# Scheduling of the row moves through E, timing of the post-mix gain row, and SBUF placement of the statistics buffer

A Trainium2 kernel in raw Bass, reviewed for correctness before it was run.

## The reference

~~~python
import jax, jax.numpy as jnp
from jax import lax
import numpy as np
import math
D_MODEL = 2048
BATCH = 1
SEQ = 256
DEPTH = 1
CHUNK = 64
Q_BLOCK = 128
N_MIXERS = 3
RMS_EPS = 1e-6
SB_HEADS = 16
SB_HEAD_DIM = D_MODEL // SB_HEADS
HG_HEADS = 16
HG_KEY_DIM = D_MODEL // HG_HEADS
HG_VAL_DIM = D_MODEL // HG_HEADS
HG_WIDTH = HG_HEADS * HG_KEY_DIM
MLA_HEADS = 16
MLA_NOPE = 128
MLA_ROPE = 64
MLA_V = 128
MLA_Q_RANK = 768
MLA_KV_RANK = 512
ROPE_THETA = 10000.0
D_FF = 4 * D_MODEL
def _n_layers_of(m):
    return len(range(m, DEPTH, N_MIXERS))
def rms_norm(x, g):
    xf = x.astype(jnp.float32)
    y = xf * lax.rsqrt(jnp.mean(xf * xf, axis=-1, keepdims=True) + RMS_EPS)
    return (y * g.astype(jnp.float32)).astype(x.dtype)
def _sweep_query_blocks(block_fn, queries):
    B, S = queries[0].shape[:2]
    nb = S // Q_BLOCK
    blocked = tuple(a.reshape(B, nb, Q_BLOCK, *a.shape[2:]).swapaxes(0, 1) for a in queries)
    starts = jnp.arange(nb, dtype=jnp.int32) * Q_BLOCK
    out = lax.map(lambda xs: block_fn(xs[0], *xs[1]), (starts, blocked))
    return out.swapaxes(0, 1).reshape(B, S, *out.shape[3:])
def stick_breaking_mixer(h, w_qkv, w_o):
    B, S, _ = h.shape
    qkv = h @ w_qkv
    q, k, v = [a.reshape(B, S, SB_HEADS, SB_HEAD_DIM) for a in jnp.split(qkv, 3, axis=-1)]
    key_idx = jnp.arange(S)
    scale = SB_HEAD_DIM ** -0.5
    def block(q0, qb):
        z = jnp.einsum('bqhd,bkhd->bhqk', qb, k).astype(jnp.float32) * scale
        t = q0 + jnp.arange(Q_BLOCK)
        mask = key_idx[None, :] < t[:, None]
        log_one_minus = jnp.where(mask, -jax.nn.softplus(z), 0.0)
        after = lax.cumsum(log_one_minus, axis=3, reverse=True) - log_one_minus
        A = jnp.where(mask, jnp.exp(jax.nn.log_sigmoid(z) + after), 0.0)
        return jnp.einsum('bhqk,bkhd->bqhd', A.astype(v.dtype), v)
    o = _sweep_query_blocks(block, (q,))
    return o.reshape(B, S, SB_HEADS * SB_HEAD_DIM) @ w_o
def hgrn2_mixer(h, w_in, g_norm, w_o, lb):
    B, S, _ = h.shape
    N = S // CHUNK
    proj = h @ w_in
    q, fz, i, g = jnp.split(proj, [HG_WIDTH, 2 * HG_WIDTH, 2 * HG_WIDTH + HG_HEADS * HG_VAL_DIM], axis=-1)
    fz = fz.astype(jnp.float32)
    log_f = jnp.logaddexp(jnp.log(lb), jnp.log1p(-lb) + jax.nn.log_sigmoid(fz))
    k = (1.0 - lb) * jax.nn.sigmoid(-fz)
    def to_chunks(a, d):
        return a.astype(jnp.float32).reshape(B, N, CHUNK, HG_HEADS, d).transpose(1, 0, 3, 2, 4)
    xs = (to_chunks(q, HG_KEY_DIM), to_chunks(k, HG_KEY_DIM),
          to_chunks(i, HG_VAL_DIM), to_chunks(log_f, HG_KEY_DIM))
    causal = jnp.tril(jnp.ones((CHUNK, CHUNK), dtype=bool))[None, None, :, :, None]
    def step(state, chunk):
        qc, kc, vc, lfc = chunk
        b = jnp.cumsum(lfc, axis=2)
        b_last = b[:, :, -1:, :]
        o_inter = jnp.einsum('bhtc,bhcv->bhtv', qc * jnp.exp(b), state)
        diff = jnp.where(causal, b[:, :, :, None, :] - b[:, :, None, :, :], -jnp.inf)
        scores = jnp.einsum('bhtc,bhsc,bhtsc->bhts', qc, kc, jnp.exp(diff))
        o_intra = jnp.einsum('bhts,bhsv->bhtv', scores, vc)
        new_state = (jnp.exp(b_last[:, :, 0, :])[..., None] * state
                     + jnp.einsum('bhsc,bhsv->bhcv', kc * jnp.exp(b_last - b), vc))
        return new_state, o_inter + o_intra
    state0 = jnp.zeros((B, HG_HEADS, HG_KEY_DIM, HG_VAL_DIM), jnp.float32)
    _, o = lax.scan(step, state0, xs)
    o = o.transpose(1, 0, 3, 2, 4).reshape(B, S, HG_HEADS, HG_VAL_DIM)
    o = o * lax.rsqrt(jnp.mean(o * o, axis=-1, keepdims=True) + RMS_EPS) * g_norm.astype(jnp.float32)
    o = o.reshape(B, S, HG_HEADS * HG_VAL_DIM) * jax.nn.silu(g.astype(jnp.float32))
    return o.astype(h.dtype) @ w_o
def _rope_cos_sin(positions):
    inv_freq = ROPE_THETA ** (-jnp.arange(0, MLA_ROPE, 2, dtype=jnp.float32) / MLA_ROPE)
    ang = positions.astype(jnp.float32)[..., None] * inv_freq
    return jnp.cos(ang), jnp.sin(ang)
def _apply_rope(x, cos, sin):
    x1, x2 = jnp.split(x.astype(jnp.float32), 2, axis=-1)
    return jnp.concatenate([x1 * cos - x2 * sin, x1 * sin + x2 * cos], axis=-1).astype(x.dtype)
def mla_mixer(h, positions, w_dkv, q_norm, kv_norm, w_uq, w_ukv, w_o):
    B, S, _ = h.shape
    c_q, c_kv, k_pe = jnp.split(h @ w_dkv, [MLA_Q_RANK, MLA_Q_RANK + MLA_KV_RANK], axis=-1)
    c_q = rms_norm(c_q, q_norm)
    c_kv = rms_norm(c_kv, kv_norm)
    q = (c_q @ w_uq).reshape(B, S, MLA_HEADS, MLA_NOPE + MLA_ROPE)
    q_nope, q_pe = q[..., :MLA_NOPE], q[..., MLA_NOPE:]
    kv = (c_kv @ w_ukv).reshape(B, S, MLA_HEADS, MLA_NOPE + MLA_V)
    k_nope, v = kv[..., :MLA_NOPE], kv[..., MLA_NOPE:]
    cos, sin = _rope_cos_sin(positions)
    q_pe = _apply_rope(q_pe, cos[:, :, None, :], sin[:, :, None, :])
    k_pe = _apply_rope(k_pe, cos, sin)
    key_chunk = jnp.arange(S) // CHUNK
    scale = (MLA_NOPE + MLA_ROPE) ** -0.5
    def block(q0, qn, qp):
        s = (jnp.einsum('bqhd,bkhd->bhqk', qn, k_nope)
             + jnp.einsum('bqhr,bkr->bhqk', qp, k_pe)).astype(jnp.float32) * scale
        q_chunk = (q0 + jnp.arange(Q_BLOCK)) // CHUNK
        mask = key_chunk[None, :] <= q_chunk[:, None]
        p = jax.nn.softmax(jnp.where(mask, s, -jnp.inf), axis=-1)
        return jnp.einsum('bhqk,bkhd->bqhd', p.astype(v.dtype), v)
    o = _sweep_query_blocks(block, (q_nope, q_pe))
    return o.reshape(B, S, MLA_HEADS * MLA_V) @ w_o
def sq_relu_mlp(h, w1, w2):
    return jnp.square(jax.nn.relu(h @ w1)) @ w2
def first_inputs(seed: int = 0) -> dict:
    key = jax.random.key(seed)
    ks = jax.random.split(key, 20)
    n_sb, n_hg, n_mla = _n_layers_of(0), _n_layers_of(1), _n_layers_of(2)
    def w(k, shape, fan_in):
        return jax.random.normal(k, shape, jnp.float32) * (fan_in ** -0.5)
    def gain(k, shape):
        return 1.0 + 0.02 * jax.random.normal(k, shape, jnp.float32)
    return {
        "x": jax.random.normal(ks[0], (BATCH, SEQ, D_MODEL), jnp.float32),
        "positions": jnp.broadcast_to(jnp.arange(SEQ, dtype=jnp.int32), (BATCH, SEQ)),
        "norm_mix": gain(ks[1], (DEPTH, D_MODEL)),
        "norm_mlp": gain(ks[2], (DEPTH, D_MODEL)),
        "final_norm": gain(ks[3], (D_MODEL,)),
        "sb_w_qkv": w(ks[4], (n_sb, D_MODEL, 3 * SB_HEADS * SB_HEAD_DIM), D_MODEL),
        "sb_w_o": w(ks[5], (n_sb, SB_HEADS * SB_HEAD_DIM, D_MODEL), SB_HEADS * SB_HEAD_DIM),
        "hg_w_in": w(ks[6], (n_hg, D_MODEL, 3 * HG_WIDTH + HG_HEADS * HG_VAL_DIM), D_MODEL),
        "hg_lb_logits": 0.5 * jax.random.normal(ks[7], (DEPTH, HG_WIDTH), jnp.float32),
        "hg_g_norm": gain(ks[8], (n_hg, HG_VAL_DIM)),
        "hg_w_o": w(ks[9], (n_hg, HG_HEADS * HG_VAL_DIM, D_MODEL), HG_HEADS * HG_VAL_DIM),
        "mla_w_dkv": w(ks[10], (n_mla, D_MODEL, MLA_Q_RANK + MLA_KV_RANK + MLA_ROPE), D_MODEL),
        "mla_q_norm": gain(ks[11], (n_mla, MLA_Q_RANK)),
        "mla_kv_norm": gain(ks[12], (n_mla, MLA_KV_RANK)),
        "mla_w_uq": w(ks[13], (n_mla, MLA_Q_RANK, MLA_HEADS * (MLA_NOPE + MLA_ROPE)), MLA_Q_RANK),
        "mla_w_ukv": w(ks[14], (n_mla, MLA_KV_RANK, MLA_HEADS * (MLA_NOPE + MLA_V)), MLA_KV_RANK),
        "mla_w_o": w(ks[15], (n_mla, MLA_HEADS * MLA_V, D_MODEL), MLA_HEADS * MLA_V),
        "mlp_w1": w(ks[16], (DEPTH, D_MODEL, D_FF), D_MODEL),
        "mlp_w2": w(ks[17], (DEPTH, D_FF, D_MODEL), D_FF),
    }
def first_block(x, positions, norm_mix, norm_mlp, final_norm, sb_w_qkv, sb_w_o, hg_w_in,
              hg_lb_logits, hg_g_norm, hg_w_o, mla_w_dkv, mla_q_norm, mla_kv_norm,
              mla_w_uq, mla_w_ukv, mla_w_o, mlp_w1, mlp_w2):
    p_lb = jax.nn.softmax(hg_lb_logits.astype(jnp.float32), axis=0)
    lb_all = jnp.cumsum(p_lb, axis=0) - p_lb[0]
    h = x
    for i in range(DEPTH):
        m, j = i % N_MIXERS, i // N_MIXERS
        a = rms_norm(h, norm_mix[i])
        if m == 0:
            y = stick_breaking_mixer(a, sb_w_qkv[j], sb_w_o[j])
        elif m == 1:
            y = hgrn2_mixer(a, hg_w_in[j], hg_g_norm[j], hg_w_o[j], lb_all[i])
        else:
            y = mla_mixer(a, positions, mla_w_dkv[j], mla_q_norm[j], mla_kv_norm[j],
                          mla_w_uq[j], mla_w_ukv[j], mla_w_o[j])
        h = h + y
        h = h + sq_relu_mlp(rms_norm(h, norm_mlp[i]), mlp_w1[i], mlp_w2[i])
    return rms_norm(h, final_norm)
LEFT_CHUNKS = 8
BAND = LEFT_CHUNKS + 1
MIX_WIDTH = D_MODEL
ATTN_WIDTH = MIX_WIDTH // 2
POOL_WIDTH = MIX_WIDTH - ATTN_WIDTH
HEAD_DIM = 128
N_HEADS = ATTN_WIDTH // HEAD_DIM
REL_CLIP = 128
POOL_WINDOWS = (2, 4, 8, 16)
N_POOL_GROUPS = len(POOL_WINDOWS)
POOL_GROUP = POOL_WIDTH // N_POOL_GROUPS
IN_WIDTH = 3 * ATTN_WIDTH + POOL_WIDTH
D_FF_2 = 5632
CONV_WIDTH = 3
NORM_EPS = 1e-6
def rms_norm_2(x, g):
    xf = x.astype(jnp.float32)
    y = xf * lax.rsqrt(jnp.mean(xf * xf, axis=-1, keepdims=True) + NORM_EPS)
    return (y * g.astype(jnp.float32)).astype(x.dtype)
def _band_bias_index():
    q_pos = np.arange(CHUNK) + LEFT_CHUNKS * CHUNK
    k_pos = np.arange(BAND * CHUNK)
    rel = np.clip(q_pos[:, None] - k_pos[None, :], -REL_CLIP, REL_CLIP)
    return (rel + REL_CLIP).astype(np.int32)
def chunked_attention(q, k, v, rel_bias):
    B, S, H, Dh = q.shape
    N = S // CHUNK
    qc = q.reshape(B, N, CHUNK, H, Dh)
    pad = ((0, 0), (LEFT_CHUNKS * CHUNK, 0), (0, 0), (0, 0))
    kc = jnp.pad(k, pad).reshape(B, N + LEFT_CHUNKS, CHUNK, H, Dh)
    vc = jnp.pad(v, pad).reshape(B, N + LEFT_CHUNKS, CHUNK, H, Dh)
    scale = 1.0 / math.sqrt(Dh)
    scores = jnp.concatenate(
        [jnp.einsum('bnqhd,bnkhd->bnhqk', qc, kc[:, j:j + N],
                    preferred_element_type=jnp.float32) for j in range(BAND)],
        axis=-1) * scale
    bias = rel_bias.astype(jnp.float32)[:, _band_bias_index()]
    scores = scores + bias[None, None]
    key_chunk = np.repeat(np.arange(BAND), CHUNK)
    valid = (jnp.arange(N)[:, None] + key_chunk[None, :]) >= LEFT_CHUNKS
    scores = jnp.where(valid[None, :, None, None, :], scores, jnp.float32(-1e30))
    probs = jax.nn.softmax(scores, axis=-1).astype(v.dtype)
    out = 0.0
    for j in range(BAND):
        out = out + jnp.einsum('bnhqk,bnkhd->bnqhd',
                               probs[..., j * CHUNK:(j + 1) * CHUNK], vc[:, j:j + N])
    return out.reshape(B, S, H, Dh)
def multiscale_pool(u, pool_w, pool_scale):
    B, S, _ = u.shape
    uf = u.astype(jnp.float32)
    cs = jnp.cumsum(uf, axis=1)
    pos_count = jnp.arange(1, S + 1, dtype=jnp.float32)
    groups = []
    for g, w in enumerate(POOL_WINDOWS):
        sl = slice(g * POOL_GROUP, (g + 1) * POOL_GROUP)
        csg = cs[..., sl]
        shifted = jnp.pad(csg, ((0, 0), (w, 0), (0, 0)))[:, :S]
        count = jnp.minimum(pos_count, jnp.float32(w))[None, :, None]
        groups.append((csg - shifted) / count - uf[..., sl])
    pooled = jnp.stack(groups, axis=2).astype(u.dtype)
    mixed = jnp.einsum('bsgc,gcd->bsgd', pooled, pool_w).reshape(B, S, POOL_WIDTH)
    return mixed * pool_scale
def causal_dwconv(u, conv_w, conv_b):
    S = u.shape[1]
    up = jnp.pad(u, ((0, 0), (CONV_WIDTH - 1, 0), (0, 0)))
    out = conv_b
    for t in range(CONV_WIDTH):
        out = out + up[:, t:t + S] * conv_w[t]
    return out
def second_inputs(seed: int = 0) -> dict:
    key = jax.random.key(seed)
    ks = jax.random.split(key, 16)
    f32 = jnp.float32
    nrm = lambda k, shape, s: jax.random.normal(k, shape, f32) * s
    gain = lambda k, n: 1.0 + 0.02 * jax.random.normal(k, (DEPTH, n), f32)
    return {
        "x": nrm(ks[0], (BATCH, SEQ, D_MODEL), 1.0),
        "pre_mix_g": gain(ks[1], D_MODEL),
        "w_in": nrm(ks[2], (DEPTH, D_MODEL, IN_WIDTH), D_MODEL ** -0.5),
        "rel_bias": nrm(ks[3], (DEPTH, N_HEADS, 2 * REL_CLIP + 1), 0.1),
        "pool_w": nrm(ks[4], (DEPTH, N_POOL_GROUPS, POOL_GROUP, POOL_GROUP), POOL_GROUP ** -0.5),
        "pool_scale": gain(ks[5], POOL_WIDTH),
        "w_o": nrm(ks[6], (DEPTH, MIX_WIDTH, D_MODEL), MIX_WIDTH ** -0.5),
        "post_mix_g": gain(ks[7], D_MODEL),
        "pre_ffn_g": gain(ks[8], D_MODEL),
        "w_up": nrm(ks[9], (DEPTH, D_MODEL, 2 * D_FF_2), D_MODEL ** -0.5),
        "conv_w": nrm(ks[10], (DEPTH, CONV_WIDTH, 2 * D_FF_2), CONV_WIDTH ** -0.5),
        "conv_b": nrm(ks[11], (DEPTH, 2 * D_FF_2), 0.01),
        "w_down": nrm(ks[12], (DEPTH, D_FF_2, D_MODEL), D_FF_2 ** -0.5),
        "post_ffn_g": gain(ks[13], D_MODEL),
    }
def second_block(x, pre_mix_g, w_in, rel_bias, pool_w, pool_scale, w_o, post_mix_g,
              pre_ffn_g, w_up, conv_w, conv_b, w_down, post_ffn_g):
    B, S, _ = x.shape
    for l in range(DEPTH):
        h = rms_norm_2(x, pre_mix_g[l])
        z = h @ w_in[l]
        q = z[..., :ATTN_WIDTH].reshape(B, S, N_HEADS, HEAD_DIM)
        k = z[..., ATTN_WIDTH:2 * ATTN_WIDTH].reshape(B, S, N_HEADS, HEAD_DIM)
        v = z[..., 2 * ATTN_WIDTH:3 * ATTN_WIDTH].reshape(B, S, N_HEADS, HEAD_DIM)
        u = z[..., 3 * ATTN_WIDTH:]
        a = chunked_attention(q, k, v, rel_bias[l]).reshape(B, S, ATTN_WIDTH)
        p = multiscale_pool(u, pool_w[l], pool_scale[l])
        m = jnp.concatenate([a, p], axis=-1) @ w_o[l]
        x = x + rms_norm_2(m, post_mix_g[l])
        h = rms_norm_2(x, pre_ffn_g[l])
        up = causal_dwconv(h @ w_up[l], conv_w[l], conv_b[l])
        y = (jax.nn.gelu(up[..., :D_FF_2], approximate=True) * up[..., D_FF_2:]) @ w_down[l]
        x = x + rms_norm_2(y, post_ffn_g[l])
    return x
def setup_inputs(seed=0):
    out = dict(first_inputs(seed))
    for name, value in second_inputs(seed + 1).items():
        if name != "x":
            out[name + "_2"] = value
    return out
def reference(
    x, positions, norm_mix, norm_mlp, final_norm, sb_w_qkv, sb_w_o, hg_w_in, hg_lb_logits,
    hg_g_norm, hg_w_o, mla_w_dkv, mla_q_norm, mla_kv_norm, mla_w_uq, mla_w_ukv, mla_w_o, mlp_w1,
    mlp_w2, pre_mix_g_2, w_in_2, rel_bias_2, pool_w_2, pool_scale_2, w_o_2, post_mix_g_2,
    pre_ffn_g_2, w_up_2, conv_w_2, conv_b_2, w_down_2, post_ffn_g_2,
):
    x = first_block(
        x, positions, norm_mix, norm_mlp, final_norm, sb_w_qkv, sb_w_o, hg_w_in, hg_lb_logits,
        hg_g_norm, hg_w_o, mla_w_dkv, mla_q_norm, mla_kv_norm, mla_w_uq, mla_w_ukv, mla_w_o,
        mlp_w1, mlp_w2,
    )
    return second_block(
        x, pre_mix_g_2, w_in_2, rel_bias_2, pool_w_2, pool_scale_2, w_o_2, post_mix_g_2,
        pre_ffn_g_2, w_up_2, conv_w_2, conv_b_2, w_down_2, post_ffn_g_2,
    )
_drawn_inputs = setup_inputs
def setup_inputs(seed=0):
    import zlib
    import numpy as np
    out = dict(_drawn_inputs(seed))
    spreads = {}
    factors = {'norm_mix': 3.372,
     'norm_mlp': 2.848,
     'pre_mix_g_2': 3.315,
     'rel_bias_2': 4.647,
     'pool_scale_2': 3.78,
     'post_mix_g_2': 3.456,
     'pre_ffn_g_2': 3.311,
     'conv_b_2': 6.974,
     'post_ffn_g_2': 4.804}
    for name, (base, spread) in spreads.items():
        noise = np.random.default_rng([zlib.crc32(name.encode()), seed]).standard_normal(out[name].shape)
        drawn = base * np.exp(spread * noise) if base else spread * noise
        out[name] = __import__('jax').numpy.asarray(drawn.astype(out[name].dtype))
    for name, factor in factors.items():
        out[name] = (out[name] * factor).astype(out[name].dtype)
    return out
~~~

## The kernel before

This version failed with a data race:

~~~text
RaceCondition: Single-core race (core 0)
WRITE(E) without proper synchronization with prior op READ(E) which is DVE instruction #202, but this WRITE is only synchronized with DVE instructions through #199. The current op is SDMA packets on HWDGE queue of SP (qSPDynamicHW) engines 0,1,2,3,4,5,6,7,8,9,10,11,12,13,14,15 (#198 on engine 0).
Prior Instruction I-5903 : DVE StreamTranspose wait:S[s_rows_moved]>=64 out=[dt.float32@T1_set:[[1024, 128], [1, 1024]]] in=[dt.float32@E_set:[[1536, 128], [32, 4], [128, 8], [1, 32]]]  update:S[s_blocks_turned]++1
Current Instruction I-404 :  SP DMACopy wait:S[s_rows_passed]>=64 out=[dt.float32@E_set:[[1536, 32], [128, 8], [1, 128]]] in=[dt.float32@passed_rows_set+131072:[[512, 32], [16384, 8], [1, 128]]] queue=qSPDynamicHW mode=Copy oob_is_err=True cce_op=AluOpType.bypass single_packet=False ant_dge_precooked=True  update:S[s_rows_moved]+=16
~~~

Parts that the change does not touch are left out, as marked.

~~~python
import concourse.bass as bass
from concourse import mybir
from contextlib import ExitStack
F32 = mybir.dt.float32
F32R = mybir.dt.float32r
ALU = mybir.AluOpType
ACT = mybir.ActivationFunctionType
MAX_X = mybir.AxisListType.X
KT = 16
TOK = 256
STRIP = 512
NRAW = 6
NW = 5
LEAD = NW - 1
HELD = 5
EPS = 1e-6
QSCALE = 128.0 ** -0.5
WINDOWS = (2, 4, 8, 16)
BLOCKS = ((0, 0), (0, 1), (1, 1))
SPANS = ((slice(0, 128), 0), (slice(128, 384), 4))
ALL8 = tuple(range(8))
class Plan:
# ... lines 23 to 31 left out
    def step(self, kind, **kw):
        self.steps.append(dict(kind=kind, **kw))
        return self.steps[-1]
    def after(self, i, job, ahead=False):
        jobs = self.later_steps.setdefault(i, [])
        jobs.insert(0 if ahead else len(jobs), job)
    def later(self, n, job):
        self.after(self.at + n, job)
def plan_program(sem):
    p = Plan(sem)
    step, done, after, later = p.step, p.done, p.after, p.later
    free = {n: [] for n in ("QK1", "T0", "T1", "E", "zs", "set0", "set1", "set2", "mT", "qk0", "qk1", "v0", "v1", "A0", "A1")}
    st = {}
# ... lines 45 to 65 left out
    def strip(w, col, ks, mov, tiles, evac, koff=0):
        first = len(p.pieces)
        strips[0] += 1
        for n, kp in enumerate(ks):
            src = (w, "rows", kp * 256, col)
            p.pieces.append(dict(src=src, shape=2, mov=mov, kt=2 * (kp - koff), tiles=tiles, kind="N", first=n == 0,
                                 last=n == len(ks) - 1, evac=evac, early=None, strip=strips[0]))
        return first
    def strip_pair(w, s4, ks, tail, mov, tiles, evacs, koff=0):
        first, n = len(p.pieces), len(ks) - tail
        for i in range(2):
            strip(w, (s4 + i) * STRIP, ks, mov, tiles, evacs[i], koff)
        a, b = p.pieces[first:first + len(ks)], p.pieces[first + len(ks):]
        p.pieces[first:] = a[:n] + b[:n] + a[n:] + b[n:]
        return first
    def squares(n, buf, need, odd="T1"):
        name = odd if n % 2 else "E"
        sq, half = done("sq_squared"), done("sq_halved")
        quart = done("sq_quartered") if n else None
        total = done("sq_total")
        step("squares", n=n, src=buf, buf=name, need=need, free=list(free[name]), zs_free=list(free["zs"]),
             sq=sq, half=half, quart=quart, total=total, before=st.get("total") if n else None)
        free[name] = [total]
        st["total"] = total
    def rms(name, col):
        s = side_set()
        total, mean, root = done("rms_total"), done("rms_mean"), done("rms_root")
        rec, sq, prod = done("rms_rec"), done("rms_rec"), done("rms_rec")
        r, scaled = done("rms_r"), done("rms_r")
        step("rms", set=s, col=col, need=st["total"], free=list(free[f"set{s}"]), ones=ones0,
             total=total, mean=mean, root=root, rec=rec, sq=sq, prod=prod, r=r, scaled=scaled)
        free["zs"], free[f"set{s}"] = [total], [mean]
        st[name + "c"] = scaled
    def row_squares(n, need, gained=False):
        sq = [done("row_squared") for t in range(2)]
        step("row_squares", n=n, need=need, gained=gained, t0_free=list(free["T0"]), done=sq)
        free["T0"], st["rows_sq"] = [sq[1]], sq[1]
        return sq
    def row_norm(squared=False, into=None):
        total, mean, root = done("row_total"), done("rms_mean"), done("rms_root")
        rec, sq, prod, r = done("rms_rec"), done("rms_rec"), done("rms_rec"), done("rms_r")
        square = done("rms_r") if squared else None
        step("row_norm", need=st["rows_sq"], total=total, mean=mean, root=root, rec=rec, sq=sq, prod=prod, r=r, into=into, square=square)
        if squared:
            st["r2sq"] = square
        if into:
            st[into] = r
    def row_pair():
        total, mean = done("row_total", 2), done("rms_mean", 2)
        first = dict(root=done("rms_root"), rec=done("rms_rec"), sq=done("rms_rec"), prod=done("rms_rec"), r=done("rms_r"))
        square, moved, mean2 = done("rms_moved"), done("rms_moved"), done("rms_mean")
        second = dict(root=done("rms_root"), rec=done("rms_rec"), sq=done("rms_rec"), prod=done("rms_rec"), r=done("rms_r"))
        both, scaled = done("rms_r"), done("rms_r")
        step("row_pair", need=st["rows_sq"], total=total, mean=mean, first=first,
             square=square, moved=moved, mean2=mean2, second=second, both=both, scaled=scaled)
        st["r3c"], st["r4c"] = first["r"], scaled
    def turn(n, gain_name, need):
        s = side_set()
        turned = [done("rows_turned") for i in range(3)]
        hi = [done("tile_hi") for j in range(4)]
        lo = [done("tile_lo") for j in range(4)]
        step("turn", n=n, set=s, gain=gain_name, tiles=(0, 1, 2, 3), need=[*need, ident, *free[f"set{s}"]], added=None,
             turned=turned, hi=hi, lo=lo)
        free[f"set{s}"] = [lo[3]]
        tile_hl[4 * n:4 * n + 4] = lo
    def move_rows(n, gain_name, need):
        moved = done("rows_moved", 4 * 16)
        step("move_rows", n=n, need=need, free=list(free["E"]), passed=done("rows_passed", 32), done=moved)
        def turn_blocks():
            turned = done("blocks_turned")
            hi = [done("tile_hi") for j in range(4)]
            lo = [done("tile_lo") for j in range(4)]
            step("turn_blocks", n=n, gain=gain_name, need=[moved, *free["T1"]], turned=turned, hi=hi, lo=lo)
            free["E"], free["T1"] = [turned], [lo[3]]
            tile_hl[4 * n:4 * n + 4] = lo
        later(3 if n == 3 else 4, turn_blocks)
    def trip(s, k, n, how, col, need, landed_to):
        if st.get("landing"):
            st["landing"].append(lambda: trip(s, k, n, how, col, need, landed_to))
            return
        st["landing"] = [lambda: landed_to(moved)]
        staged = [done("rows_staged") for t in range(2)]
        squared = [done("rows_squared_up") for t in range(2)] if how == "relu" else None
        passed, moved = done("strip_passed", 32), done("strip_moved", 4 * 16)
        step("stage_rows", n=n, set=s, mm=k, how=how, col=col, need=need, t0_free=list(free["T0"]), staged=staged, squared=squared,
             passed=passed, held=st.get(("trip", n % 2)))
        st["trip", n % 2] = moved
        free[f"set{s}"] = [staged[1]]
        free["T0"] = [moved]
        def back():
            step("land_rows", n=n, passed=passed, done=moved)
            later(2, landed)
        def landed():
            first, *others = st["landing"]
            st["landing"] = []
            first()
            for job in others:
                job()
        later(2, back)
    trips = [0]
    def next_trip():
        trips[0] += 1
        return trips[0] - 1
    def common(s, k, need=()):
        copied, summed = done("low_copied"), done("low_added")
        kw = dict(set=s, mm=k, zs_free=list(free["zs"]), copied=copied, t1_free=list(need), summed=summed)
        free["zs"], free[f"set{s}"] = [summed], [summed]
        return summed, kw
    def evac_qk(which, g, col, rname):
        n = next_trip()
        def f(s, k):
            def landed(moved):
                turned = done("qk_turned")
                step("turn_strip", to="qk", g=g, which=which, need=[moved, *free[f"qk{g % 2}"], *(free["QK1"] if g == 1 else [])],
                     done=turned)
                free["T0"] = [turned]
                st["k" if which else "q", g] = turned
            def go():
                trip(s, k, n, "copy", col, [st[rname]], landed)
            if rname in st:
                go()
            else:
                later(6, go)
        return f
    def evac_v(g, blk):
        def f(s, k):
            d = done("v_scaled", 2)
            step("scale_v", g=g, blk=blk, set=s, mm=k, need=[st["r1c" if blk == 1 else "r4c"], *free[f"v{g % 2}"]], done=d)
            free[f"set{s}"] = [d]
            st["v", g] = d
        return f
    def sb_scores(g):
        def f():
            s = side_set()
            mm, z, ab, ex, ln = done("sb_mm"), done("sb_act"), done("sb_act"), done("sb_act"), done("sb_act")
            soft, cut = done("sb_soft"), done("past_kept", 2)
            step("sb_scores", g=g, set=s, need=[st["q", g], st["k", g], *free[f"set{s}"]], zs_free=list(free["zs"]),
                 e_free=list(free["E"]), mm=mm, z=z, ab=ab, ex=ex, ln=ln, soft=soft, cut=cut)
# ... lines 204 to 237 left out
    for j in range(4):
        after(6 + j, lambda j=j: squares(j, ("xT", j), [tx[2 * j], tx[2 * j + 1]], "QK1"))
    after(13, lambda: rms("r1", "a"))
    after(first["k", 0] + 6, lambda: step("ready_exp"))
    for g in range(4):
        at = first["v", g] + (0 if g else 2)
        after(at + 4, sb_scores(g))
        after(at + 11, sb_weights(g))
        after(at + 15, values(g, 1))
    def evac_rows(s4, gain_name=None, scaled=False, more=None):
        def f(s, k):
            added = [done("rows_added") for t in range(2)]
            step("add_products", s4=s4, set=s, mm=k, x_rows=x_rows[-1], factor=st["r2sq"] if scaled else None, done=added)
            free[f"set{s}"] = [added[1]]
            if gain_name == "mlp":
                row_squares(s4, added)
                move_rows(s4, "mlp", added)
            if gain_name == "pre2":
                sq = row_squares(s4, added)
                def gained():
# ... lines 258 to 261 left out
                    if s4 < 3:
                        move_rows(s4, "pre2", g)
                    else:
                        later(2, lambda: turn(s4, "pre2", g))
                later(1, gained)
            if more:
# ... lines 268 to 294 left out
    for c, n in enumerate((6, 5, 5)):
        for j in range(n):
            i = strip("mlp_w1", (at + j) * STRIP, ALL8, "aHL", tile_hl, evac_relu(4 * j))
            if at + j == 0:
                after(i + 3, lambda: row_norm(squared=True))
        for s4 in range(4):
            i = strip("mlp_w2", s4 * STRIP, tuple(range(2 * at, 2 * (at + n))), "hid1", hid_tiles,
                      evac_rows(s4, "pre2" if c == 2 else None, True, load_bias if c == 2 and s4 == 3 else None),
                      koff=2 * at)
            if c == 1 and s4 == 0:
                after(i, final_row)
        at += n
    def norm_x(q):
# ... lines 308 to 313 left out
    def evac_pool(u):
        n = next_trip()
        def f(s, k):
            def landed(moved):
# ... lines 318 to 321 left out
                for i in range(2 * u + 2):
                    rounds.append((done("win_added"), done("win_copied")))
                step("windows", u=u, turned=turned, w_free=list(free["qk1"]), rounds=rounds)
                last = list(rounds[-1])
                free["E"], free["qk1"] = last, last
                later(5 if u == 0 else 8, lambda: means(last))
            def means(last):
                m = [(done("mean_tail"), done("mean_head"), done("mean_head")) for j in range(2)]
# ... lines 330 to 337 left out
    def evac_mix(j):
# ... lines 339 to 345 left out
        return f
    first2 = {}
    u0 = strip("w_in_2", 3072, ALL8, "aHL", tile_hl, evac_pool(0))
    strip("w_in_2", 3072 + STRIP, ALL8, "aHL", tile_hl, evac_pool(1))
    def pool_piece(j):
        p.pieces.append(dict(src=("pool_w_2", "groups", 2 * j, 0), shape=4, mov="oHL2", kt=4 * j, tiles=pool_tiles,
                             kind="P", first=True, last=True, evac=evac_mix(j), early=None, strip=None))
    for g in range(2):
        first2["q", g] = strip("w_in_2", g * STRIP, ALL8, "aHL", tile_hl, evac_qk(0, g, "bq", "r4c"))
        if g == 0:
            pool_piece(0)
        first2["k", g] = strip("w_in_2", 1024 + g * STRIP, ALL8, "aHL", tile_hl, evac_qk(1, g, "b", "r4c"))
        if g == 0:
            pool_piece(1)
        first2["v", g] = strip("w_in_2", 2048 + g * STRIP, ALL8, "aHL", tile_hl, evac_v(g, 2))
    first2["o"] = len(p.pieces)
    after(u0 + 4, row_pair)
    after(u0 + 6, lambda: free["qk0"].append(st["final_used"]))
    for j in range(4):
        after(u0 + 8 + j, norm_x(j))
    def sm_scores(g):
        def f():
# ... lines 368 to 372 left out
            def less_max():
                top, neg = done("sm_max", 2), done("sm_max")
                step("sm_max", need=b1, top=top, neg=neg)
                later(1, lambda: exps(neg))
            def exps(neg):
                ex = done("sm_exp", 8)
                step("sm_exp", need=neg, done=ex)
                later(2, lambda: over_sum(ex))
            def over_sum(ex):
                rec, d = done("sm_rec"), done("sm_over", 3)
# ... lines 383 to 394 left out
    for g in range(2):
        after(first2["v", g] + 4, sm_scores(g))
        after(first2["v", g] + 13, sm_turn(g))
        after(first2["v", g] + 15, values(g, 2))
    def mixed_row():
        st["mixed_row"] = done("mixed_row", 16)
        step("row_of_gains", name="mixed", need=list(free["A0"] + free["A1"]), done=st["mixed_row"])
    def evac_mixed(s4):
        def f(s, k):
            sq = [done("row_squared") for t in range(2)]
            kept = [done("row_kept") for t in range(2)]
            t0_free = list(free["T0"])
            free["T0"] = [sq[1]]
            if s4 == 3:
                total, st["part"] = done("row_total"), done("row_total")
                step("part_sums", need=st["row_sq"], total=total, part=st["part"])
            st["row_sq"] = sq[1]
            step("keep_rows", s4=s4, set=s, mm=k, t0_free=t0_free, row=st["mixed_row"], sq=sq, kept=kept,
                 weighted=(0, 1) if s4 < 3 else (0,))
            free[f"set{s}"] = [kept[1]]
            st["kept", s4] = kept
            if s4 < 3:
                return
            warm, side = done("kept_warm"), side_set()
            mean, root = done("rms_mean"), done("rms_root")
            rec, sq2, prod, r = done("rms_rec"), done("rms_rec"), done("rms_rec"), done("rms_r")
            step("mixed_norm", set=side, free=list(free[f"set{side}"]), sq=sq, warm=warm, part=st["part"], mean=mean, root=root, rec=rec, sq2=sq2, prod=prod, r=r)
            free[f"set{side}"] = [warm]
            added = {}
            def add_rows(n):
                added[n] = [done("rows_added", 2) for h in range(3 if n == 0 else 1)]
                step("add_rows", n=n, need=[r, *st["kept", n], st["x2", n]],
                     done=added[n])
            def tiles(n, which=(0, 1, 2, 3)):
                if 0 in which:
                    st["turned"] = [done("rows_turned") for i in range(3)]
                    st["t_hi"] = [done("tile_hi") for j in range(4)]
                    st["t_lo"] = [done("tile_lo") for j in range(4)]
                hi, lo = st["t_hi"], st["t_lo"]
                turning = step("turn" if 0 in which else "turn_inside", n=n, set=side, gain="ffn", tiles=which,
                               need=[ident, *free[f"set{side}"]], added=added[n], turned=st["turned"], hi=hi, lo=lo)
                tile_hl[4 * n:4 * n + 4] = lo
                if 3 in which:
                    free[f"set{side}"] = [lo[3]]
                return turning
            add_rows(0)
            tiles(0, (0, 1))
            add_rows(1)
            p.pieces[p.at + 1]["early"] = dict(hi=st["t_hi"], lo=st["t_lo"], turning=tiles(0, (2, 3)))
            step("keep_last", set=s, row=st["mixed_row"], kept=kept[1])
            free[f"set{s}"] = [kept[1]]
            def second_tiles():
                tiles(1)
                add_rows(3)
                move_rows(3, "ffn", added[3] * 2)
                add_rows(2)
            later(1, second_tiles)
            later(3, lambda: tiles(2))
            for n in range(4):
                later(2 * n + 1, lambda n=n: row_squares(n, [added[n][-1]] * 2))
        return f
    for s4 in (0, 2):
        strip_pair("w_o_2", s4, (4, 5, 6, 7, 0, 1, 2, 3), 0 if s4 else 2, "oHL2", oHL_tiles, [evac_mixed(s4), evac_mixed(s4 + 1)])
    after(first2["o"] + 4, mixed_row)
    after(first2["o"] + 16, lambda: step("ready_sqrt", need=None))
    conv_in = done("conv", 16)
    def evac_conv(j, which, t0):
        n = next_trip()
        def f(s, k):
            name = "E" if which else "zs"
            def landed(moved):
                u = done("conv_turned")
                step("turn_strip", to="T1", need=[moved, *free["T1"]], done=u)
                free["T0"] = [u]
                c = [done("conv_newest") for m in range(4)]
                step("conv_newest", which=which, j=j, need=[u, conv_in, *free[name]], c=c)
                free["T1"] = [c[3]]
                later(1, lambda: older(u, c, 0))
                later(1, lambda: older(u, c, 2))
                later(2, lambda: gated(st["older", which]))
            def older(u, c, m0):
                d1 = [done("conv_older") for m in range(2)]
                d2 = [done("conv_older") for m in range(2)]
                step("conv_older", which=which, j=j, m0=m0, c=c, d1=d1, d2=d2)
                st["older", which] = d2[1]
                free["T1"] = [d2[1], c[3]]
            def gated(c):
                if not which:
                    st["gelu"] = done("gelu")
                    step("gelu", need=c, done=st["gelu"])
                    return
                g = done("gated")
                step("gate", need=[c, st["gelu"]], done=g)
                free["zs"] = [g]
                def halves():
                    hi, lo = done("hid_hi"), done("hid_lo")
                    step("gate_halves", t0=t0, need=[g, *k], hi=hi, lo=lo)
                    free["E"] = [lo]
                    hid_tiles[t0:t0 + 4] = [lo] * 4
                later(2, halves)
            def go():
                trip(s, k, n, "copy", "b", [st["r6"]], landed)
            if "r6" in st:
                go()
            else:
                later(2, go)
        return f
    outs = [0]
    def evac_y(c, s4):
        def f(s, k):
            if c == 0:
                d = [done("y_kept") for t in range(2)]
                step("y_first", s4=s4, set=s, mm=k, done=d)
                free[f"set{s}"] = [d[1]]
                return
            for t in range(2):
                y, q = done("y_summed"), done("y_squared")
                g = done("y_gained") if s4 < 3 else done("y_gained_last")
                kw = dict(t=t, s4=s4, set=s, mm=k[t], t0_free=list(free["T0"]), y=y, q=q, g=g, g_row=st["g_row"])
                free["T0"] = [q]
                st["yg", t, s4] = g
                if s4 == 2:
                    st["yq", t] = q
                if s4 < 3:
                    step("y_sum", **kw)
                    free[f"set{s}"] = [y]
# ... lines 521 to 525 left out
                for b in (0, 2, 3, 1):
                    by = "dve" if b != 1 else "act" if t else "pool"
                    parts.append((b, st["yg", t, b], done("out_scaled") if b == 1 else None, done(f"out_made_{by}")))
                    outs[0] += 16
                side = dict(side=side_set(), side_free=list(free[f"set{side_set()}"]), summed_out=done("out_mm"), ident=ident) if t else {}
# ... lines 531 to 537 left out
    for c, n in enumerate((6, 5)):
        for j in range(n):
            for which in range(2):
                i = strip("w_up_2", which * 5632 + (at + j) * STRIP, ALL8, "aHL", tile_hl, evac_conv(at + j, which, 4 * j))
                if at + j + which == 0:
                    after(i + 8, lambda: row_norm(into="r6"))
        for s4 in (0, 2):
            i = strip_pair("w_down_2", s4, tuple(range(2 * at, 2 * (at + n))), 0 if s4 else 2, "hid2", hid_tiles,
                           [evac_y(c, s4), evac_y(c, s4 + 1)], koff=2 * at)
            if c == 1 and s4 == 0:
                after(i + 1, gain_rows)
                after(i + 12, lambda: step("ready_sqrt", need=None))
        at += n
    N = len(p.pieces)
# ... lines 552 to 571 left out
    def load_rows(c):
        x_rows.append(done("x_rows", 16))
        step("load_rows", c=c, done=x_rows[-1])
    for c in range(8):
        after(30 + c, lambda c=c: load_rows(c))
    def load_x_rest(i):
        if NRAW + i < 8:
# ... lines 579 to 589 left out
    def later_constants():
        step("counts", done=counts)
    after(60, later_constants)
    after(60, lambda: step("load_conv", done=conv_in))
    split(0)
    split(1)
# ... lines 596 to 598 left out
    for i in range(N):
        q = p.pieces[i]
        p.at = i
        while n_split <= (i + LEAD if i > 2 else i + 1):
            split(n_split)
            n_split += 1
        need = []
        if q["kind"] == "P":
            need += free["set2"]
        elif q["first"]:
            now[0] = 1 - now[0]
            set_of[q["strip"]] = now[0]
            need += free[f"set{now[0]}"]
        for j in range(q["kt"], q["kt"] + q["shape"]):
            tok = q["tiles"][j]
            if q["early"]:
                continue
            if seen_tiles.get(tok[0].name, 0) < tok[1]:
                seen_tiles[tok[0].name] = tok[1]
                need.append(tok)
        q["set"], q["n"] = 2 if q["kind"] == "P" else set_of[q["strip"]], i
        if i < N - HELD:
            step("products", i=i, need=need, lo=(lo_sem, i + 1), rows=(0, 1), row0=q["kind"] == "N" and q["last"],
                 half=half[i][2] if i < 3 else None)
            k = (mm_sem, i + 1)
            if q["kind"] == "N" and q["last"]:
                rows0 += 1
                k = [(row0_sem, rows0), k]
        else:
            step("products", i=i, need=need, lo=(lo_sem, i + 1), rows=(0,), row0=q["last"], half=None)
            held.append(i)
            if q["last"]:
                rows0 += 1
                for n in held:
                    step("products", i=n, need=[], lo=None, rows=(1,), row0=False, half=None)
                k = [(row0_sem, rows0), (mm_sem, N)]
        if q["last"]:
            q["evac"](q["set"], k)
        for job in p.later_steps.pop(i, ()):
            job()
    for i in sorted(p.later_steps):
        p.at = i
        for job in p.later_steps[i]:
            job()
    p.outs = outs[0]
    return p
def build(nc, A, out):
    with ExitStack() as ctx:
        def sb(name, shape, dt=F32):
            return ctx.enter_context(nc.sbuf_tensor(name, shape, dt))
        xN = sb("xN", [128, 2, 2048])
        QK = sb("QK", [128, 4096])
        raw = sb("raw", [128, NRAW * 1024])
        Wh = sb("Wh", [128, NW, 1024], F32R)
        Wl = sb("Wl", [128, NW, 1024], F32R)
        T0 = sb("T0", [128, 4, TOK])
        T1 = sb("T1", [128, 4, TOK])
        zs = sb("zs", [128, 1536])
        ident = sb("ident", [128, 128])
        tri = sb("tri", [128, 128])
        tri_r, ones_r = sb("tri_r", [128, 128], F32R), sb("ones_r", [128, 128], F32R)
        ones = sb("ones", [128, 128])
        gains = sb("gains", [128, 120])
        conv = sb("conv", [128, 4, 88])
        rs = sb("rs", [128, 24])
        small = sb("small", [128, 16])
        ic16 = sb("ic16", [128, 4, 16])
        ps = [ctx.enter_context(nc.psum_tensor(f"ps{i}", [128, n, 512], F32)) for i, n in enumerate((2, 2, 4))]
        def area(*specs):
            with ExitStack() as phase:
                return [phase.enter_context(nc.sbuf_tensor(n, sh, dt)) for n, sh, dt in specs]
        E_lo, = area(("E_lo", [128, 1536], F32R))
        E = sb("E", [128, 1536])
        def attention_area(n):
            return area((f"A{n}", [128, 2, 4, 384], F32), (f"vb{n}", [128, 4096 // 2], F32),
                        (f"oHL{n}", [128, KT, 2 * TOK], F32R))
        aHL, = area(("aHL", [128, KT, 2 * TOK], F32R))
        g_row, = area(("g_row", [128, 2048], F32))
        sb("front", [128, 8192])
        A1, vb1, oHL1 = attention_area(1)
        xT, = area(("xT", [128, KT, TOK], F32))
        E_hi, = area(("E_hi", [128, 2, 1536], F32R))
        hid1, = area(("hid1", [128, 24, 2 * TOK], F32R))
        A2, vb2, oHL2 = attention_area(2)
        mixed_row, = area(("mixed_row", [128, 2048], F32))
        hid2, = area(("hid2", [128, 24, 2 * TOK], F32R))
        sb("back", [128, 24 * 2 * TOK])
        rs2 = sb("rs2", [128, 32])
        xn = QK[:, :].rearrange("p (t n) -> p t n", t=2)
        qk = QK[:, :].rearrange("p (g w h q) -> p g w h q", g=2, w=2, h=4)
        mT = QK[:, :].rearrange("p (t q) -> p t q", t=KT)
        W0, W1 = mT[:, 8:12, :], mT[:, 12:16, :]
        Bt = vb2[:, :].rearrange("p (h k) -> p h k", h=8)
        vbv = {n: v[:, :].rearrange("p (j t n) -> p j t n", j=2, t=2) for n, v in ((1, vb1), (2, vb2))}
        oHLs = {1: oHL1, 2: oHL2}
        rawv = raw[:, :].rearrange("p (s n) -> p s n", s=NRAW)
        stage = raw[:, 0:4096].rearrange("p (t n) -> p t n", t=2)
        Z3 = zs[:, :].rearrange("p (h q) -> p h q", h=4)
        Z4 = zs[:, 0:1024].rearrange("p (t q) -> p t q", t=4)
        E4 = E[:, 0:1024].rearrange("p (t q) -> p t q", t=4)
        passed = nc.dram_tensor("passed_rows", (4, 256, STRIP), F32, kind="Internal").ap()
        passed_probs = nc.dram_tensor("passed_probs", (2, 128, 1536), F32, kind="Internal").ap()
        probs = E[:, :].rearrange("p (a h b n) -> p h b a n", a=4, h=4, b=3)
        moved_probs = zs[:, :].rearrange("p (c n) -> p c n", c=4)
        prob_blocks = zs[:, :].rearrange("p (c m n) -> p m c n", c=4, m=12)
        moved_rows = E[:, 0:1024].rearrange("p (c n) -> p c n", c=8)
        moved_blocks = E[:, 0:1024].rearrange("p (c j n) -> p j c n", c=8, j=4)
        diag = zs[:, 512:640]
        final_row = QK[:, 0:2048]
        junk = T0[:, :, :].rearrange("p t q -> p (t q)")
        strip_rows = T0[:, :, :].rearrange("p t q -> p (t q)").rearrange("p (t n) -> p t n", t=2)
        strip_landed = T0[:, :, :].rearrange("p t q -> p (t q)").rearrange("p (c n) -> p c n", c=8)
        strip_blocks = T0[:, :, :].rearrange("p t q -> p (t q)").rearrange("p (c j n) -> p j c n", c=8, j=4)
        passed_strip = nc.dram_tensor("passed_strip", (2, 256, STRIP), F32, kind="Internal").ap()
        cols = {"a": rs[:, 8:10], "b": rs[:, 10:12], "aq": rs2[:, 24:26], "bq": rs2[:, 26:28]}
        row_sums = rs[:, 12:20].rearrange("p (t j) -> p t j", t=2)
        def turned_tile(s, i):
            return ps[s][:, (2, 3, 0, 0)[i], (0, 0, 0, TOK)[i]:(TOK, TOK, TOK, 2 * TOK)[i]]
        gained_sums = rs2[:, 16:24].rearrange("p (t j) -> p t j", t=2)
        square_buf = {"E": E4, "T1": T1[:, :, :], "QK1": mT[:, 8:12, :]}
        movs = {"aHL": aHL, "oHL1": oHL1, "oHL2": oHL2, "hid1": hid1, "hid2": hid2}
        G = {n: gains[:, 16 * j:16 * j + 16] for j, n in enumerate(("mix", "mlp", "pre2", "ffn"))}
        G["pool"] = gains[:, 64:72]
        p = plan_program(lambda name: ctx.enter_context(nc.semaphore(name)))
        pieces, N = p.pieces, p.N
        def three(s):
            return ps[s][:, 0:3, :].rearrange("p b n -> p (b n)")
        def moments(t, of=None):
            of = rs if of is None else of
            return [of[:, 2 * j + t.start:2 * j + t.stop] for j in range(4)]
        def xT4(q):
            return xT[:, 4 * q:4 * q + 4, :]
        def attention_weights(g, blk, h, b, n):
            if blk == 1:
                return A1[:, g % 2, :, :].rearrange("p h n -> p (h n)").rearrange("p (b h q) -> p b h q", b=3, h=4)[:, b:b + n, h, :]
            return A2[:, g % 2, h, b * 128:(b + n) * 128]
        def x_chunk(c):
            return xT[:, 2 * c:2 * c + 2, :].rearrange("p t q -> p (t q)")
        def source(q):
            w, how, at, col = q["src"]
            if how == "rows":
                return A[w][0][at:at + 256, col:col + STRIP].rearrange("(t p) n -> p t n", p=128)
            return A[w][0][at:at + 2].rearrange("g (t p) n -> p (g t) n", p=128)
        def sync_program(e):
            made = {}
            sent = 0
            for st in p.steps:
                k = st["kind"]
                if k == "load_x":
                    c = st["c"]
                    e.dma_start(x_chunk(c), A["x"][c]).then_inc(st["done"][0], 16)
                elif k == "load_rows":
                    t, cs = st["c"] // 4, slice(st["c"] % 4 * STRIP, (st["c"] % 4 + 1) * STRIP)
                    e.dma_start(xN[:, t, cs], A["x_rows"][t * 128:(t + 1) * 128, cs]).then_inc(st["done"][0], 16)
                elif k == "move_rows":
                    n, cs = st["n"], slice(st["n"] * STRIP, (st["n"] + 1) * STRIP)
                    for t in range(2):
# ... lines 756 to 803 left out
        def scalar_program(e):
# ... lines 805 to 809 left out
            for st in p.steps:
# ... lines 811 to 863 left out
                elif k == "row_of_gains":
                    name, dst = {"final": ("final_norm", final_row), "mixed": ("post_mix_g_2", mixed_row[:, :]),
                                 "last": ("post_ffn_g_2", g_row[:, :])}[st["name"]]
                    src = bass.AP(tensor=A[name].tensor, offset=0, ap=[[0, 128], [1, 2048]])
# ... lines 868 to 880 left out
                elif k == "row_pair":
# ... lines 882 to 884 left out
                    e.wait_ge(*st["mean2"])
                    mean, r, y, h = moments(slice(0, 2), rs2)
                    e.activation(r, mean, ACT.Sqrt).then_inc(st["second"]["root"][0], 1)
                elif k == "stage_rows":
# ... lines 889 to 970 left out
                elif k == "conv_newest":
                    C = E4 if st["which"] else Z4
# ... lines 973 to 1011 left out
        def vector_program(e):
# ... lines 1013 to 1027 left out
            for st in p.steps:
# ... lines 1029 to 1070 left out
                elif k == "row_pair":
                    a, b = cols["a"], cols["b"]
                    mean, gained, r3_sq = rs[:, 0:2], rs2[:, 8:10], rs2[:, 10:12]
                    mean2 = moments(slice(0, 2), rs2)[0]
                    total, gained_total = rs[:, 22:24], rs2[:, 12:14]
                    e.wait_ge(*st["need"])
                    e.tensor_reduce(total, row_sums[:, :, :], MAX_X, ALU.add).then_inc(st["total"][0], 1)
# ... lines 1078 to 1088 left out
                    e.tensor_scalar(mean2, gained, EPS, None, ALU.add).then_inc(st["mean2"][0], 1)
                    newton(st["second"], b, slice(0, 2), st["second"]["sq"], rs2)
                    e.wait_ge(*st["second"]["r"])
                    e.tensor_tensor(b, b, a, ALU.mult).then_inc(st["both"][0], 1)
# ... lines 1093 to 1164 left out
                elif k == "keep_last":
                    cs = slice(3 * STRIP, 4 * STRIP)
                    e.tensor_tensor(xn[:, 1, cs], ps[st["set"]][:, 1, :], mixed_row[:, cs], ALU.mult).then_inc(st["kept"][0], 1)
                elif k == "hid_halves":
                    t0 = st["t0"]
# ... lines 1170 to 1235 left out
                elif k == "keep_rows":
                    cs = slice(st["s4"] * STRIP, (st["s4"] + 1) * STRIP)
                    e.wait_ge(*st["row"])
                    for t in st["weighted"]:
                        e.wait_ge(*st["sq"][t])
                        e.tensor_tensor(xn[:, t, cs], ps[st["set"]][:, t, :], mixed_row[:, cs], ALU.mult).then_inc(st["kept"][t][0], 1)
                elif k == "part_sums":
                    total = rs[:, 22:24]
# ... lines 1244 to 1254 left out
                elif k == "conv_older":
                    C = E4 if st["which"] else Z4
# ... lines 1257 to 1314 left out
        def pool_program(e):
# ... lines 1316 to 1320 left out
            for st in p.steps:
# ... lines 1322 to 1332 left out
                elif k == "squares":
                    B = square_buf[st["buf"]]
# ... lines 1335 to 1383 left out
        def tensor_program(e):
# ... lines 1385 to 1448 left out
            for st in p.steps:
                k = st["kind"]
                if k == "products":
                    q = pieces[st["i"]]
                    P = ps[q["set"]]
# ... lines 1454 to 1474 left out
                elif k == "rms":
                    P = ps[st["set"]]
# ... lines 1477 to 1540 left out
        p.out = ctx.enter_context(nc.semaphore("s_out"))
        p.warm = ctx.enter_context(nc.semaphore("s_table_ready"))
# ... lines 1543 to 1558 left out
_INS = ["sb_w_qkv", "sb_w_o", "mlp_w1", "mlp_w2", "w_in_2", "pool_w_2", "w_o_2", "w_up_2", "w_down_2", "final_norm", "post_mix_g_2",
       "post_ffn_g_2"]
_MOVED = {"mlp_w1": slice(0, 4), "norm_mlp": slice(0, 4), "w_in_2": slice(0, 3), "pre_mix_g_2": slice(0, 3),
          "w_up_2": slice(3, 4), "pre_ffn_g_2": slice(3, 4)}
_GAINS = ["norm_mix", "norm_mlp", "pre_mix_g_2", "pre_ffn_g_2", "pool_scale_2"]
def kernel(**inputs):
# ... lines 1565 to 1592 left out
    for name, a in arrays.items():
        feed[f"in_{name}_dram"] = a
        args[name] = nc.dram_tensor(f"in_{name}_dram", a.shape, _mybir.dt.from_np(a.dtype), kind="ExternalInput").ap()
    out = nc.dram_tensor("out_0_dram", (1, 256, 2048), F32, kind="ExternalOutput").ap()
# ... lines 1597 to 1600 left out
~~~

## The change

The step planner now keeps at most one row move through `E` in flight: a move requested while another is pending is queued and issued once the pending move's block transpose has been planned. The broadcast load of the post-mix gain row is planned four pieces later, after the last attention values that use the memory it shares. The small statistics tensor `rs2` is allocated with the other permanent buffers, so no phase area can cover it.

~~~diff
--- before.py
+++ after.py
@@ -128,8 +128,12 @@
              turned=turned, hi=hi, lo=lo)
         free[f"set{s}"] = [lo[3]]
         tile_hl[4 * n:4 * n + 4] = lo
     def move_rows(n, gain_name, need):
+        if st.get("moving"):
+            st["moving"].append(lambda: move_rows(n, gain_name, need))
+            return
+        st["moving"] = [None]
         moved = done("rows_moved", 4 * 16)
         step("move_rows", n=n, need=need, free=list(free["E"]), passed=done("rows_passed", 32), done=moved)
         def turn_blocks():
             turned = done("blocks_turned")
@@ -137,8 +141,11 @@
             lo = [done("tile_lo") for j in range(4)]
             step("turn_blocks", n=n, gain=gain_name, need=[moved, *free["T1"]], turned=turned, hi=hi, lo=lo)
             free["E"], free["T1"] = [turned], [lo[3]]
             tile_hl[4 * n:4 * n + 4] = lo
+            waiting, st["moving"] = st["moving"][1:], []
+            for job in waiting:
+                job()
         later(3 if n == 3 else 4, turn_blocks)
     def trip(s, k, n, how, col, need, landed_to):
         if st.get("landing"):
             st["landing"].append(lambda: trip(s, k, n, how, col, need, landed_to))
@@ -454,9 +461,9 @@
                 later(2 * n + 1, lambda n=n: row_squares(n, [added[n][-1]] * 2))
         return f
     for s4 in (0, 2):
         strip_pair("w_o_2", s4, (4, 5, 6, 7, 0, 1, 2, 3), 0 if s4 else 2, "oHL2", oHL_tiles, [evac_mixed(s4), evac_mixed(s4 + 1)])
-    after(first2["o"] + 4, mixed_row)
+    after(first2["o"] + 8, mixed_row)
     after(first2["o"] + 16, lambda: step("ready_sqrt", need=None))
     conv_in = done("conv", 16)
     def evac_conv(j, which, t0):
         n = next_trip()
@@ -660,8 +667,9 @@
         ones = sb("ones", [128, 128])
         gains = sb("gains", [128, 120])
         conv = sb("conv", [128, 4, 88])
         rs = sb("rs", [128, 24])
+        rs2 = sb("rs2", [128, 32])
         small = sb("small", [128, 16])
         ic16 = sb("ic16", [128, 4, 16])
         ps = [ctx.enter_context(nc.psum_tensor(f"ps{i}", [128, n, 512], F32)) for i, n in enumerate((2, 2, 4))]
         def area(*specs):
@@ -682,9 +690,8 @@
         A2, vb2, oHL2 = attention_area(2)
         mixed_row, = area(("mixed_row", [128, 2048], F32))
         hid2, = area(("hid2", [128, 24, 2 * TOK], F32R))
         sb("back", [128, 24 * 2 * TOK])
-        rs2 = sb("rs2", [128, 32])
         xn = QK[:, :].rearrange("p (t n) -> p t n", t=2)
         qk = QK[:, :].rearrange("p (g w h q) -> p g w h q", g=2, w=2, h=4)
         mT = QK[:, :].rearrange("p (t q) -> p t q", t=KT)
         W0, W1 = mT[:, 8:12, :], mT[:, 12:16, :]
~~~

## The check

The check is the build for the chip, then a run in the instruction-level simulator with its race detector on. The run must end, and the outputs must be finite and agree with the reference within bounds. The ways it can end:

A. it passes
B. a data race: two accesses to the same memory (SBUF, PSUM or DRAM) that nothing orders, a PSUM bank conflict among them
C. a semaphore race: a wait that different increments can meet, or an increment or clear that is not ordered with a wait and can change what the wait sees
D. deadlock or hang: instructions wait on each other for ever, whether the build finds the cycle, the simulator stops, or the run times out
E. NaN or inf turns up in an output or on the way
F. wrong values: finite, but they differ from the reference by more than the check allows
G. a read of memory that was never written or still holds another tile's data, or an access out of bounds
H. the build refuses the kernel: no space, an operand or instruction that the hardware rules do not allow, or a check of the builder such as low-precision accumulation
I. the chip stops the program with an error

## The review, before the run

**E between moves (the reported race).** SP writes `E` in `move_rows`, and DVE reads it in `turn_blocks`. Previously a second move took `free=list(free["E"])` before the first move's `turn_blocks` had set `free["E"]`.

Now the second call is appended to `st["moving"]` and run from inside `turn_blocks`, after `free["E"], free["T1"] = [turned], [lo[3]]`. Its SP wait therefore names the `blocks_turned` value of the DVE read.

With several jobs waiting, the list is reset to `[]`. The first job sets `[None]` and the rest queue again. No job is lost or issued twice.

**Counts.** `done("rows_moved", 64)` and `done("rows_passed", 32)` are taken at emission, so counts follow SP program order. The second move's writes into `E` follow the wait for `blocks_turned`, which itself follows `rows_moved >= 64`. Increments of two moves can no longer mix.

**Tokens late for the products?** A delayed `turn_blocks` also delays the `tile_hl` update, and a product planned too early would carry a stale token. The first block's output-projection lines are hidden, so the `w_o_2` pair layout is assumed.
- From first piece o, the evacuations fall at o+13, o+15, o+23 and o+31.
- Moves are then emitted at o+13, o+17, o+23 and o+31; turns at o+17, o+21, o+27 and o+34.
- The first `mlp_w1` strip starts at o+32 and needs kt 12 at o+38. This is in time.
- If the last two evacuations were two pieces apart, at e and e+2, turn 3 would land at e+7 and kt 12 would be needed at e+9. This is still in time.

**Other stages.** For `pre2`, strips are 10 pieces long and each move takes 4, so nothing queues. For `ffn` there is one move, planned at i+1 and turned at i+4. `tiles(2)` is planned at i+3, so the `tile_lo` counts stay monotonic.

**E, T1 and passed_rows neighbours.** No visible E or T1 user is planned inside a move's window. `conv_newest` with `which=1` and `windows` come later. Reuse of `passed_rows` slots is ordered through `rows_moved`, the tiles and the products.

**Gain row over A2.** `mixed_row` is 2048 words at the base of the A2 area. It covers all 1536 words of half 0 and 512 of half 1. `values(1, 2)` is planned at v+15, and `first2["o"]` is v+8, so that is o+7. At o+4 the list `free["A1"]` was stale; at o+8 it includes the last values step, provided that hidden function updates the list directly. The first reader, `keep_rows`, is planned at o+13 and waits on `st["row"]`.

**rs2 placement.** An attention area is 3072+2048+8192 = 13312 words, while `back` is 12288. The old `rs2` after `back` lay on oHL kt 14, columns 0 to 31. Pool outputs there could overwrite `bq` before the second q strip. The new place is permanent and outside every area.

**Space.** Permanent tensors through `front` come to 39136 words. Adding 13312 gives 52448 words, or 209792 bytes. The Trainium skill's SBUF page gives about 208 KiB (212992 bytes) usable, so it fits.

**Deadlock.** The visible engine programs walk `p.steps` in order. A queued move follows the `turn_blocks` step it waits on, and ACT's wait for the values follows the PE step. No cycle was found.

**Layout and numerics.** The 32x32 transpose gives tile j the features a*128 + j*32 + n. `_MOVED` lists exactly the moved tiles: 0 to 3, 0 to 2, and 3. The change leaves the arithmetic alone.

**Least trusted.** The second half of the kernel ran after the old failure point, so that run gives no evidence for it. The hidden `values`, `sm_turn` and `norm_x` bodies rest on the same pattern of lists read at planning time. A further stale release list would most likely show as a data race.

Chances: A 0.57, B 0.24, C 0.03, D 0.03, E 0.02, F 0.07, G 0.02, H 0.01, I 0.01.

Forecast: A

## The result

The version passed the check. It also gave the right result on a Trainium2 chip.

## Why

**The shared strip E.** The failing run names the pair exactly. The prior read is a DVE StreamTranspose waiting on `s_rows_moved` >= 64, which is one move's four increments of 16. The racing write is an SP copy waiting on `s_rows_passed` >= 64, which is two moves of 32. Its source offset 131072 is 256 * 512, slot 1 of `passed_rows`. So nothing kept the second move from refilling `E` before the first move's blocks had been turned.

The cause was the time at which a list was read. `move_rows` takes `free=list(free["E"])` when it is planned, and only `turn_blocks`, three or four pieces later, sets `free["E"], free["T1"] = [turned], [lo[3]]`. A second move planned in that gap got an older list.

The changed version sends such a call to `st["moving"].append(...)`. `turn_blocks` runs the queue only after it has stored the new tokens, so the second move's list holds the first `turned`. Running the jobs before the assignment to `free["E"]` would have copied the stale list again. Leaving out the reset to `[]` would have kept every later move in the queue, and its tiles would never have been turned.

**No cycle from the new wait.** The planner emits the first `turn_blocks` step first and the second `move_rows` step after it. SP in the later step waits for DVE in the earlier one, and the `need` list of that DVE step names the first move's copies and older T1 users.

**Delayed tokens.** A product planned before `tile_hl` is updated would carry an old token. If the first block's projection uses the visible `strip_pair` layout, starting at piece o, evacuations fall at o+13, o+15, o+23 and o+31. The turns come at o+17, o+21, o+27 and o+34. The next strip starts at o+32 and reaches tile 12 at o+38. That leaves four pieces of room. The layout itself stands in omitted lines; the reported race between moves 0 and 1 fits it but does not prove it.

**The gain row.** `mixed_row` takes 2048 words from the base of an area whose first tensor, `A2`, holds two halves of 1536 words. It therefore reaches 512 words into half 1. `values(1, 2)` is planned at `first2["v", 1] + 15`, and `first2["o"]` is eight pieces after that strip's start, so it falls at o+7, with o now `first2["o"]`. The load at o+4 copied `free["A0"] + free["A1"]` too early; o+8 is after it. The first evacuation that reads `st["mixed_row"]` is at o+13, so the load cannot be planned much later either.

**rs2.** An attention area is 3072 + 2048 + 8192 = 13312 words, and `back` reserves 12288. If addresses are given out in declaration order, the old `rs2` lay 7168 words into `oHL2`, in row 14. Declared beside `rs`, it is outside every area. The peak is then 52448 words, or 209792 bytes, within the roughly 208 KiB that the Trainium skill's page "SBUF — State Buffer" gives as usable.

**Not settled.** The old run stopped at the race on `E`. Whether the early gain row or the old `rs2` would have failed by itself was not run. No version with only one of the three changes is shown. The bodies of `values`, `sm_turn` and `evac_mix` are omitted; only the pass speaks for them.

## On a chip

A simulator pass leaves open how the engines and DMA queues interleave in real time; the run on a Trainium2 chip gave the right result, though the number of runs and their timing are not shown. The full-count wait on `rows_moved` matters there: the Trainium skill's page "DMA: Bandwidth & Descriptors" says two DMAs in flight on one semaphore can fill each other's count, and the queue keeps two moves from doing so.

## The review in hindsight

The forecast was right. The step that decided it was reading where the second move's list is taken: it is "run from inside `turn_blocks`, after `free["E"], free["T1"] = [turned], [lo[3]]`". Together with the reset of the queue, that closes the reported race and shows that no move is lost.

The review then asked what the delay costs, counted pieces up to the first product that reads the last tiles, and found room. It did the same for the gain row (o+7 against o+8) and for the words of `rs2` under the attention area.

Its doubt about `values`, `sm_turn` and `norm_x` concerned omitted lines and was marked as such. One link was left unused: offset 131072 and the two counts of 64 in the race report identify the pair as moves 0 and 1, which fits its assumption that the second evacuation comes before the first turn.

## What to carry to other kernels

Where a planner copies a buffer's release list when a step is planned, check that every earlier user of the buffer has stored its token by then; a release stored by a delayed job leaves a gap in which a second request gets a stale list. A queue closes the gap for the requests that go through it, so other users of the buffer still need the check. It must start the next job after the new token is stored, and where its jobs pass the same busy test, the busy mark must be cleared before they run. Then count what the delay moves: the first consumer of the delayed result must still be planned later. When a race report carries semaphore counts and offsets, divide them by the increments and slot size per use to name the two uses.
